# Hybrid layer: state-space scan, gated convolution, memory attention, output projection

A Trainium2 kernel in Tile, and a series of changes to it. Each change is traced through the code, then its result is given.

The kernel processes 2048 tokens in four blocks of 512. For each block `prep` normalises and transposes the input, `proj` multiplies it by slices of `w_in`, and Python generators interleave the state-space, convolution, gate and attention branches before `outproj` (`outproj_last` for the last block) multiplies by `w_out`, adds the residual and normalises. Float32 operands of the projections are split into a high and a low float32r half, and `mm3` forms three matmuls from them on the tensor engine, accumulating in PSUM. The vector, scalar and GpSimd engines do the elementwise work, and DMAs issued from `nc.sync` move data to and from DRAM. Tile pools with a few slots per tag hold the working data; Tile tracks reads and writes, makes the semaphores, and delays a tile's first write until a slot of its tag is released.

## The inputs

The reference program's inputs, by name, type and shape:

~~~text
x: float32 [1, 2048, 1024]
mem: float32 [1, 256, 1024]
norm_g: float32 [1, 1024]
w_in: float32 [1, 1024, 2816]
ssm_lam_re: float32 [1, 24, 64]
ssm_lam_im: float32 [1, 24, 64]
ssm_b_re: float32 [1, 24, 64, 16]
ssm_b_im: float32 [1, 24, 64, 16]
ssm_c_re: float32 [1, 24, 16, 64]
ssm_c_im: float32 [1, 24, 16, 64]
ssm_d: float32 [1, 384]
ssm_log_dt: float32 [1, 24]
w_glu: float32 [1, 384, 384]
b_glu: float32 [1, 384]
conv_w: float32 [1, 3, 384]
conv_b: float32 [1, 384]
mem_norm_g: float32 [1, 1024]
w_mem_kv: float32 [1, 1024, 512]
w_out: float32 [1, 1024, 1024]
final_norm_g: float32 [1024]
~~~

## The kernel

This version passes the check below.

~~~python
import math
from contextlib import ExitStack
import concourse.bass as bass
import concourse.tile as tile
from concourse import mybir
from concourse.masks import make_identity
from concourse._compat import with_exitstack
F32 = mybir.dt.float32
F32R = mybir.dt.float32r
AF = mybir.ActivationFunctionType
ALU = mybir.AluOpType
AX = mybir.AxisListType
P = 128
SEQ = 2048
DM = 1024
KT = DM // P
WS = 384
WM = 256
NG = 24
NST = 64
NH = 16
NMEM = 256
HEADS = 4
TCH = 8
NQ = 4
QL = SEQ // NQ
XB, WB = 2, 3
NCH = QL // TCH
GB = 6
NB = NG // GB
TW = 512
SWAP = [(i + 16) % 32 for i in range(32)]
EPS = 1e-6
MAGIC = 12582912.0
C_AIN, C_AG, C_CIN, C_CB, C_CC, C_CG, C_Q, C_QG = 0, 384, 768, 1152, 1536, 1920, 2304, 2560
@with_exitstack
def hymba_layer_kernel(
    ctx: ExitStack,
    tc: tile.TileContext,
    x, mem, norm_g, w_in, lam_re, lam_im, b_re, b_im, c_re, c_im, ssm_d, log_dt,
    w_glu, b_glu, conv_w, conv_b, mem_norm_g, w_mem_kv, w_out, final_norm_g,
    out,
):
    nc = tc.nc
    V, S, G, T = nc.vector, nc.scalar, nc.gpsimd, nc.tensor
    xs = x[0]
    const = ctx.enter_context(tc.tile_pool(name="const", bufs=1))
    wst = ctx.enter_context(tc.tile_pool(name="wst", bufs=2))
    wsl = ctx.enter_context(tc.tile_pool(name="wsl", bufs=WB))
    kvp = ctx.enter_context(tc.tile_pool(name="kvp", bufs=1))
    hnp = ctx.enter_context(tc.tile_pool(name="hnp", bufs=1))
    xst = ctx.enter_context(tc.tile_pool(name="xst", bufs=XB))
    stab = ctx.enter_context(tc.tile_pool(name="stab", bufs=2))
    swk = ctx.enter_context(tc.tile_pool(name="swk", bufs=2))
    tmp = ctx.enter_context(tc.tile_pool(name="tmp", bufs=1))
    sml = ctx.enter_context(tc.tile_pool(name="sml", bufs=2))
    dram = ctx.enter_context(tc.tile_pool(name="dram", bufs=1, space=bass.MemoryType.DRAM))
    ps_mm = ctx.enter_context(tc.tile_pool(name="ps_mm", bufs=3, space=bass.MemoryType.PSUM))
    ps_tr = ctx.enter_context(tc.tile_pool(name="ps_tr", bufs=2, space=bass.MemoryType.PSUM))
    ps_po = ctx.enter_context(tc.tile_pool(name="ps_po", bufs=1, space=bass.MemoryType.PSUM))
    ps_ss = ctx.enter_context(tc.tile_pool(name="ps_ss", bufs=2, space=bass.MemoryType.PSUM))
    def f32(ap):
        return ap.bitcast(F32)
    def tt(o, a, b, op, e=V):
        e.tensor_tensor(o, a, b, op)
    def mm3(ps, lh, ll, rh, rl, first, last, **kw):
        T.matmul(ps, lh, rh, start=first, stop=False, **kw)
        T.matmul(ps, lh, rl, start=False, stop=False, **kw)
        T.matmul(ps, ll, rh, start=False, stop=last, **kw)
    def split(hi, lo, src, e=V):
        S.copy(hi, src)
        tt(lo, src, f32(hi), ALU.subtract, e)
    def row_rstd(ss, n, tag, name):
        v, r, a, r2 = (sml.tile([P, n], F32, tag=f"{tag}{z}", name=f"{name}{z}") for z in "vrao")
        V.tensor_scalar(v, ss, 1.0 / DM, EPS, ALU.mult, ALU.add)
        tt(r, v, mhalf[:, :n], ALU.pow, G)
        tt(a, r, r, ALU.mult)
        tt(a, a, v, ALU.mult)
        V.tensor_scalar(a, a, -0.5, 1.5, ALU.mult, ALU.add)
        tt(r2, r, a, ALU.mult)
        return r2
    def sumsq(xt, ss, junk):
        S.activation(junk, xt, AF.Square, accum_out=ss)
    ident = const.tile([P, P], F32, name="ident")
    make_identity(nc, ident)
    mhalf = const.tile([P, 4], F32, name="mhalf")
    V.memset(mhalf, -0.5)
    ng_b = const.tile([P, DM], F32, name="ng_b")
    fg_b = const.tile([P, DM], F32, name="fg_b")
    cw = const.tile([P, 3, 3], F32, name="cw")
    cb = const.tile([P, 3], F32, name="cb")
    bg = const.tile([P, 3], F32, name="bg")
    a_dram = dram.tile([NQ, WS, QL], F32, name="a_dram")
    g_dram = dram.tile([NQ, WS, QL], F32, name="g_dram")
    t_dram = dram.tile([NB, P, GB * TW], F32, name="t_dram")
    def load_small():
        with nc.allow_non_contiguous_dma(reason="small vectors"):
            for k in range(3):
                nc.sync.dma_start(cw[:, :, k], conv_w[0, k].rearrange("(t p) -> p t", p=P))
            nc.sync.dma_start(cb, conv_b[0].rearrange("(t p) -> p t", p=P))
            nc.sync.dma_start(bg, b_glu[0].rearrange("(t p) -> p t", p=P))
        V.tensor_scalar_mul(bg, bg, 0.5)
    def wtile(src, rows, cols, name, e=G, dst=None):
        kt = rows // P
        st = wst.tile([P, kt, cols], F32, tag="ws", name=name + "_st")
        nc.sync.dma_start(st, src.rearrange("(k p) n -> p k n", p=P))
        if isinstance(dst, bass.AP):
            sl = dst
        else:
            sl = (dst or wsl).tile([P, 2, kt, cols], F32R, tag="wl", name=name)
        split(sl[:, 0], sl[:, 1], st, e)
        return sl
    def rows_T(xt, dst, o, name):
        for h in range(2):
            pt = ps_tr.tile([P, 4, P], F32, tag="tr", name=f"{name}_{h}")
            for k in range(4):
                T.transpose(pt[:, k, :], xt[:, (4 * h + k) * P:(4 * h + k + 1) * P], ident)
            ks = slice(4 * h, 4 * h + 4)
            split(dst[0][:, ks, o], dst[1][:, ks, o], pt)
            yield
    rot = const.tile([P, 2, NG], F32, name="rot")
    rho = const.tile([P, NG], F32, name="rho")
    phs, php = ExitStack(), ExitStack()
    sconst = phs.enter_context(tc.tile_pool(name="sconst", bufs=1))
    pro = php.enter_context(tc.tile_pool(name="pro", bufs=1, side="right"))
    sst, late = {}, {}
    def st_(name, shape=(P, NG)):
        return sconst.tile(list(shape), F32, name="s_" + name)
    sgn = st_("sgn", (P, 1))
    L1, L2 = (st_(q, (P, TCH, NG)) for q in ("L1", "L2"))
    A1, A2 = (st_(q, (P, TCH + 1, NG)) for q in ("A1", "A2"))
    U1 = st_("U1", (P, 2, NG, 16))
    Uw = st_("Uw", (P, 2, 2, NG))
    B1, B2, C1, C2, R0 = (st_(q, (P, NG, NH)) for q in ("B1", "B2", "C1", "C2", "R0"))
    Dg = st_("Dg", (NH, NG, NH))
    Kp = st_("Kp", (NH, GB, 15 * NH))
    def ssm_prologue():
        def jt(name, shape=(P, NG), dtype=F32):
            return pro.tile(list(shape), dtype, tag="j_" + name, name="j_" + name)
        lam_ = jt("lam_", (NG, 2, NST))
        for z, src in enumerate((lam_re, lam_im)):
            nc.sync.dma_start(lam_[:, z, :], src[0])
        ldt = jt("ldt")
        nc.sync.dma_start(ldt, log_dt[0].partition_broadcast(P))
        b1, b2, bt, bo = (jt(q, (P, NG, NH)) for q in ("b1", "b2", "bt", "bo"))
        perm = jt("perm", (P, P))
        V.tensor_copy(perm.rearrange("p (k d i) -> p k d i", k=4, d=2), ident.rearrange("p (d k i) -> p k d i", k=4, d=2))
        def to_order(dst, src, nm):
            pt = ps_tr.tile([P, NG * NH], F32, tag="tr", name="tr_" + nm)
            T.matmul(pt, perm, src, start=True, stop=True)
            S.copy(dst, pt)
        yield
        lamn = jt("lamn", (NG, 2, 4, 2, 16))
        for d in range(2):
            V.tensor_copy(lamn[:, :, :, d, :], lam_.rearrange("g z (k i) -> g z k i", k=4))
        lam2 = jt("lam2", (P, 2, NG))
        pt = ps_tr.tile([P, 2, NG], F32, tag="tr", name="tr_lam")
        for z in range(2):
            T.transpose(pt[:, z, :], lamn[:, z].rearrange("g k d i -> g (k d i)"), ident[:NG, :NG])
        V.tensor_copy(lam2, pt)
        lr, li = lam2[:, 0, :], lam2[:, 1, :]
        pat = jt("pat", (P, P))
        V.memset(pat, 1.0)
        V.memset(pat.rearrange("p (k d i) -> p k d i", k=4, d=2)[:, :, 1, :], -1.0)
        tt(pat, pat, ident, ALU.mult)
        V.tensor_reduce(sgn, pat, AX.X, ALU.add)
        yield
        def expf(o, xin):
            xc, n, r, a, z, p2 = (jt(f"e{q}") for q in ("x", "n", "r", "a", "z", "p"))
            bits = jt("ebits", dtype=mybir.dt.int32)
            V.tensor_scalar(xc, xin, -120.0, 89.0, ALU.max, ALU.min)
            V.tensor_scalar(n, xc, 1.4426950408889634, MAGIC, ALU.mult, ALU.add)
            V.tensor_scalar(n, n, MAGIC, None, ALU.subtract)
            V.tensor_scalar(p2, n, -127.0, 127.0, ALU.max, ALU.add)
            V.tensor_scalar(bits, p2, 8388608.0, None, ALU.mult)
            p2 = bits.bitcast(F32)
            V.scalar_tensor_tensor(r, n, -0.693359375, xc, ALU.mult, ALU.add)
            V.scalar_tensor_tensor(r, n, 2.12194440e-4, r, ALU.mult, ALU.add)
            V.tensor_scalar(a, r, 1.9875691500e-4, None, ALU.mult)
            for c in (1.3981999507e-3, 8.3334519073e-3, 4.1665795894e-2, 1.6666665459e-1):
                V.scalar_tensor_tensor(a, a, c, r, ALU.add, ALU.mult)
            tt(z, r, r, ALU.mult)
            V.scalar_tensor_tensor(a, a, 5.0000001201e-1, z, ALU.add, ALU.mult)
            tt(a, a, r, ALU.add)
            V.scalar_tensor_tensor(o, a, 1.0, p2, ALU.add, ALU.mult)
        dt, th, mg, rad = (jt(q) for q in ("dt", "th", "mg", "rad"))
        expf(dt, ldt)
        yield
        tt(th, li, dt, ALU.mult)
        tt(mg, lr, dt, ALU.mult)
        expf(rad, mg)
        yield
        ph = jt("ph", (P, 2, TCH, NG))
        phc, phs_ = ph[:, 0], ph[:, 1]
        n, k, r, z, sp, cp, ak, ck, sk, q1, q2 = (jt(f"t{q}") for q in range(11))
        V.tensor_scalar(n, th, 2.0 / math.pi, MAGIC, ALU.mult, ALU.add)
        V.tensor_scalar(n, n, MAGIC, None, ALU.subtract)
        V.scalar_tensor_tensor(r, n, -1.5703125, th, ALU.mult, ALU.add)
        V.scalar_tensor_tensor(r, n, -4.837512969970703125e-4, r, ALU.mult, ALU.add)
        V.scalar_tensor_tensor(r, n, -7.54978995489188216e-8, r, ALU.mult, ALU.add)
        V.tensor_scalar(k, n, 0.25, MAGIC, ALU.mult, ALU.add)
        V.tensor_scalar(k, k, MAGIC, None, ALU.subtract)
        V.scalar_tensor_tensor(k, k, -4.0, n, ALU.mult, ALU.add)
        tt(z, r, r, ALU.mult)
        V.tensor_scalar(sp, z, -1.9515295891e-4, 8.3321608736e-3, ALU.mult, ALU.add)
        tt(sp, sp, z, ALU.mult)
        V.scalar_tensor_tensor(sp, sp, -1.6666654611e-1, z, ALU.add, ALU.mult)
        tt(sp, sp, r, ALU.mult)
        tt(sp, sp, r, ALU.add)
        yield
        V.tensor_scalar(cp, z, 2.443315711809948e-5, -1.388731625493765e-3, ALU.mult, ALU.add)
        tt(cp, cp, z, ALU.mult)
        V.scalar_tensor_tensor(cp, cp, 4.166664568298827e-2, z, ALU.add, ALU.mult)
        V.scalar_tensor_tensor(cp, cp, -0.5, z, ALU.add, ALU.mult)
        V.tensor_scalar(cp, cp, 1.0, None, ALU.add)
        V.scalar_tensor_tensor(ak, k, -1.0, k, ALU.mult, ALU.max)
        V.tensor_scalar(ck, ak, -1.0, 1.0, ALU.mult, ALU.add)
        V.tensor_scalar(sk, ak, -1.0, 2.0, ALU.mult, ALU.add)
        tt(sk, sk, k, ALU.mult)
        tt(q1, cp, ck, ALU.mult)
        tt(q2, sp, sk, ALU.mult)
        tt(phc[:, 0, :], q1, q2, ALU.subtract)
        tt(q1, sp, ck, ALU.mult)
        tt(q2, cp, sk, ALU.mult)
        tt(phs_[:, 0, :], q1, q2, ALU.add)
        yield
        def bc(ap, w):
            return ap.unsqueeze(1).broadcast_to([P, w, NG])
        def cmul(o, a, b, w):
            u, v = (jt(f"u{z_}", (P, 2, TCH, NG))[:, :, :w] for z_ in range(2))
            b2 = [b[:, z_].unsqueeze(1).unsqueeze(2).broadcast_to([P, 2, w, NG]) for z_ in range(2)]
            tt(u, a, b2[0], ALU.mult)
            tt(v, a, b2[1], ALU.mult)
            tt(o[:, 0], u[:, 0], v[:, 1], ALU.subtract)
            tt(o[:, 1], u[:, 1], v[:, 0], ALU.add)
        rp = jt("rp", (P, TCH, NG))
        V.tensor_copy(rp[:, 0, :], rad)
        for w in (1, 2, 4):
            cmul(ph[:, :, w:2 * w], ph[:, :, 0:w], ph[:, :, w - 1], w)
            tt(rp[:, w:2 * w], rp[:, 0:w], bc(rp[:, w - 1, :], w), ALU.mult)
        V.tensor_copy(rho, rp[:, TCH - 1, :])
        yield
        lre = jt("lre", (P, TCH + 1, NG))
        V.memset(lre[:, 0, :], 1.0)
        V.memset(A2[:, 0, :], 0.0)
        tt(lre[:, 1:], rp, phc, ALU.mult)
        fl = lambda a: a.rearrange("p k g -> p (k g)")
        V.scalar_tensor_tensor(fl(A2[:, 1:]), fl(rp), -1.0, fl(phs_), ALU.mult, ALU.mult)
        V.tensor_scalar(A1, lre, sgn, None, ALU.mult)
        for t in range(TCH):
            S.copy(L1[:, t, :], lre[:, TCH - 1 - t, :])
            S.activation(L2[:, t, :], A2[:, TCH - 1 - t, :], AF.Copy, scale=sgn)
        yield
        def renorm(a):
            v, u = jt("n1", (P, 2, NG)), jt("n2")
            tt(v, a, a, ALU.mult)
            tt(u, v[:, 0], v[:, 1], ALU.add)
            V.tensor_scalar(u, u, -0.5, 1.5, ALU.mult, ALU.add)
            tt(a, a, u.unsqueeze(1).broadcast_to([P, 2, NG]), ALU.mult)
        Ub = U1.rearrange("p z g b -> p z b g")
        V.memset(Ub[:, 0, 0, :], 1.0)
        V.memset(Ub[:, 1, 0, :], 0.0)
        V.tensor_copy(Ub[:, :, 1, :], ph[:, :, TCH - 1, :])
        renorm(Ub[:, :, 1, :])
        for w in (2, 4, 8):
            h = w // 2
            cmul(Ub[:, :, w:w + 1], Ub[:, :, h:h + 1], Ub[:, :, h, :], 1)
            renorm(Ub[:, :, w, :])
            cmul(Ub[:, :, w + 1:2 * w], Ub[:, :, 1:w], Ub[:, :, w, :], w - 1)
            yield
        prev = Ub[:, :, 8, :]
        for w in range(2):
            cmul(Uw[:, :, w:w + 1], prev.unsqueeze(2), prev, 1)
            renorm(Uw[:, :, w, :])
            prev = Uw[:, :, w, :]
        V.tensor_scalar(U1[:, 1], U1[:, 1], sgn, None, ALU.mult)
        V.tensor_scalar(Uw[:, 1], Uw[:, 1], sgn, None, ALU.mult)
        V.tensor_copy(rot, U1[:, :, :, 1])
        yield
        nr, den, fr, fi, fis, fin, li_b = (jt(q) for q in ("nr", "den", "fr", "fi", "fis", "fin", "lib"))
        V.tensor_scalar(nr, lre[:, 1, :], 1.0, None, ALU.subtract)
        V.tensor_scalar(li_b, A2[:, 1, :], -1.0, None, ALU.mult)
        tt(den, lr, lr, ALU.mult)
        tt(q1, li, li, ALU.mult)
        tt(den, den, q1, ALU.add)
        V.reciprocal(den, den)
        tt(q1, nr, lr, ALU.mult)
        tt(q2, li_b, li, ALU.mult)
        tt(q1, q1, q2, ALU.add)
        tt(fr, q1, den, ALU.mult)
        tt(q1, li_b, lr, ALU.mult)
        tt(q2, nr, li, ALU.mult)
        tt(q1, q1, q2, ALU.subtract)
        tt(fi, q1, den, ALU.mult)
        V.tensor_scalar(fis, fi, sgn, None, ALU.mult)
        V.tensor_scalar(fin, fis, -1.0, None, ALU.mult)
        yield
        def bh(ap):
            return ap.unsqueeze(2).broadcast_to([P, NG, NH])
        with nc.allow_non_contiguous_dma(reason="64 byte rows of small parameters"):
            for bd, (s1, s2) in ((b1, (b_re, b_im)), (b2, (b_im, b_re))):
                for half, src in enumerate((s1, s2)):
                    nc.sync.dma_start(bo[half * 64:half * 64 + 64], src[0].rearrange("g p h -> p g h"))
                to_order(bd.rearrange("p g h -> p (g h)"), bo.rearrange("p g h -> p (g h)"), "b")
        yield
        tt(B1, b1, bh(fr), ALU.mult)
        tt(bt, b2, bh(fin), ALU.mult)
        tt(B1, B1, bt, ALU.add)
        yield
        tt(B2, b2, bh(fr), ALU.mult)
        tt(bt, b1, bh(fis), ALU.mult)
        tt(B2, B2, bt, ALU.add)
        yield
        for cdst, (sa, sb) in ((C1, (c_re, c_im)), (C2, (c_im, c_re))):
            cn = jt("cn", (P, 3, 2, NST))
            for z_, src in enumerate((sa, sb)):
                nc.sync.dma_start(cn[:, :, z_, :], src[0].rearrange("(t g) h p -> (g h) t p", t=3))
            pt = ps_tr.tile([P, 3, P], F32, tag="tr", name="tr_c")
            for t in range(3):
                T.transpose(pt[:, t, :], cn[:, t].rearrange("q z p -> q (z p)"), ident)
            V.tensor_copy(bo.rearrange("p (t g) h -> p t (g h)", t=3), pt)
            to_order(cdst.rearrange("p g h -> p (g h)"), bo.rearrange("p g h -> p (g h)"), "c")
            yield
        V.tensor_scalar(R0, C1, sgn, None, ALU.mult)
        dd = jt("dd", (NH, NG))
        with nc.allow_non_contiguous_dma(reason="small vector"):
            nc.sync.dma_start(dd, ssm_d[0].rearrange("(g h) -> h g", h=NH))
        tt(Dg, ident[:NH, :NH].unsqueeze(1).broadcast_to([NH, NG, NH]),
           dd.unsqueeze(2).broadcast_to([NH, NG, NH]), ALU.mult)
        G.memset(Kp[:, :, 0:7 * NH], 0.0)
    def sections(tb):
        v = tb.rearrange("p (g z n) -> p g z n", g=GB, z=4)
        return dict(M=v[:, :, 0], R=v[:, :, 1], T=v[:, :, 2], E=v[:, :, 3].rearrange("p g (z c) -> p g z c", z=2))
    def new_table(b, q):
        return stab.tile([P, GB * TW], F32, tag="tb", name=f"tb{q}{b}")
    def gen_table(tb, b):
        gs = slice(b * GB, (b + 1) * GB)
        s = sections(tb)
        v4 = tb.rearrange("p (g z h t) -> p g z h t", g=GB, z=4, t=TCH)
        def lam_b(ap, d0):
            return ap[:, d0:d0 + TCH, gs].rearrange("p d g -> p g d").unsqueeze(2).broadcast_to([P, GB, NH, TCH])
        def bc_d(ap):
            return ap[:, gs, :].unsqueeze(3).broadcast_to([P, GB, NH, TCH])
        Bt, tA, tB = v4[:, :, 0], v4[:, :, 2], v4[:, :, 3]
        R = s["R"].rearrange("p g (h t) -> p g h t", t=TCH)
        tt(Bt, lam_b(L1, 0), bc_d(B1), ALU.mult)
        tt(tA, lam_b(L2, 0), bc_d(B2), ALU.mult)
        tt(Bt, Bt, tA, ALU.add)
        tt(R, lam_b(A1, 1), bc_d(C1), ALU.mult, G)
        tt(tB, lam_b(A2, 1), bc_d(C2), ALU.mult, G)
        tt(R, R, tB, ALU.add, G)
        yield
        for x_ in range(2):
            pt = ps_tr.tile([P, 3, P], F32, tag="tr", name=f"tr_m{b}{x_}")
            for g in range(3):
                T.transpose(pt[:, g, :], Bt[:, 3 * x_ + g].rearrange("p h t -> p (h t)"), ident)
            S.copy(s["M"][:, 3 * x_:3 * x_ + 3], pt)
        yield
        for x_ in range(2):
            kp = ps_tr.tile([P, 3, P], F32, tag="tr", name=f"ps_k{b}{x_}")
            for g in range(3):
                gg = 3 * x_ + g
                T.matmul(kp[:NH, g, 0:NH], B1[:, b * GB + gg, :], R0[:, b * GB + gg, :], start=True, stop=True)
                T.matmul(kp[:NH, g, NH:], B1[:, b * GB + gg, :], R[:, gg, :, 0:TCH - 1].rearrange("p h t -> p t h"),
                         start=True, stop=True)
            xs_ = slice(3 * x_, 3 * x_ + 3)
            tt(Kp[:, xs_, 7 * NH:8 * NH], kp[:NH, :, 0:NH], Dg[:, b * GB + 3 * x_:b * GB + 3 * x_ + 3, :], ALU.add)
            V.tensor_copy(Kp[:, xs_, 8 * NH:], kp[:NH, :, NH:])
        Tq = tb.rearrange("p (g z n) -> p g z n", g=GB, z=4)[:, :, 3]
        for j in range(TCH):
            nc.sync.dma_start(Tq[j::TCH], Kp[:, :, (TCH - 1 - j) * NH:(TCH - 1 - j) * NH + P])
        yield
        S.copy(s["T"].rearrange("p g (h t) -> p g h t", t=TCH), Tq.rearrange("p g (t h) -> p g h t", t=TCH))
        E = s["E"]
        V.tensor_copy(E[:, :, 0, 0:16], U1[:, 0, gs, :])
        V.tensor_copy(E[:, :, 1, 0:16], U1[:, 1, gs, :])
        for wi, w in enumerate((16, 32)):
            cw_, sw_ = (Uw[:, z, wi, gs].unsqueeze(2).unsqueeze(3).broadcast_to([P, GB, 2, w]) for z in range(2))
            t1, t2 = (swk.tile([P, GB, 2, 32], F32, tag=n_, bufs=n2, name=f"{n_}e{b}{wi}")[:, :, :, :w]
                      for n_, n2 in (("m1", 2), ("m2", 1)))
            tt(t1, E[:, :, :, :w], cw_, ALU.mult)
            tt(t2, E[:, :, :, :w], sw_, ALU.mult)
            tt(E[:, :, 0, w:2 * w], t1[:, :, 0], t2[:, :, 1], ALU.subtract)
            tt(E[:, :, 1, w:2 * w], t1[:, :, 1], t2[:, :, 0], ALU.add)
        yield
        nc.sync.dma_start(t_dram[b], tb)
        yield
    st0 = [swk.tile([P, NG], F32, tag=f"st{z}", name=f"st{z}") for z in range(2)]
    for z in range(2):
        V.memset(st0[z], 0.0)
    sst["s"] = st0
    def ain(q):
        for t in range(3):
            ps = proj(q, C_AIN + t * P, f"ai{t}")
            a_ = swk.tile([P, QL], F32, tag="ain", bufs=2, name=f"ain{q}{t}")
            S.copy(a_, ps)
            nc.sync.dma_start(a_dram[q, t * P:(t + 1) * P], a_)
            yield
    def ssm(q):
        pgt = swk.tile([P, NG, NCH], F32, tag="pg", bufs=1, name=f"pg{q}")
        nc.sync.dma_start(pgt, a_dram[q].rearrange("(g h) (t c) -> (h t) g c", h=NH, t=TCH))
        s_in, z_in = sst["s"]
        s_out, z_out = (swk.tile([P, NG], F32, tag=f"st{z}", name=f"st{z}{q}") for z in range(2))
        sst["s"] = (s_out, z_out)
        gv = g_dram[q].rearrange("(g h) (t c) -> (h t) g c", h=NH, t=TCH)
        tabs, vp = {}, {}
        def wk(tag, nm, shape=(P, GB, NCH), bufs=1):
            return swk.tile(list(shape), F32, tag=tag, bufs=bufs, name=f"{tag}{q}{nm}")
        def fl(a):
            return a.rearrange("p g c -> p (g c)")
        def table(b):
            tb = new_table(b, q)
            if q == 0:
                yield from gen_table(tb, b)
            else:
                nc.sync.dma_start(tb, t_dram[b])
            tabs[b] = sections(tb)
        def vmm(b):
            vps = ps_ss.tile([P, GB, NCH], F32, tag="ss", name=f"ps_v{q}{b}")
            for g in range(GB):
                T.matmul(vps[:, g, :], tabs[b]["M"][:, g], pgt[:, b * GB + g, :], start=True, stop=True)
            vp[b] = vps
        yield from table(0)
        vmm(0)
        yield
        for b in range(NB):
            s = tabs[b]
            E0, E1 = s["E"][:, :, 0], s["E"][:, :, 1]
            gs = slice(b * GB, (b + 1) * GB)
            vps = vp.pop(b)
            m1, m2 = wk("m1", b, bufs=2), wk("m2", b)
            V.stream_shuffle(fl(m2), fl(vps), SWAP)
            tt(m1, vps, E0, ALU.mult)
            tt(m2, m2, E1, ALU.mult)
            tt(m1, m1, m2, ALU.add)
            W = wk("W", b)
            for g in range(GB):
                gi = b * GB + g
                V.tensor_tensor_scan(W[:, g], rho[:, gi:gi + 1].broadcast_to([P, NCH]), m1[:, g],
                                     z_in[:, gi:gi + 1], ALU.mult, ALU.add)
            m2 = wk("m2", f"{b}w")
            V.stream_shuffle(fl(m2), fl(W), SWAP)
            sC = wk("sC", b, (P, GB, NCH + 1), 2)
            V.tensor_copy(sC[:, :, 0:1], s_in[:, gs].unsqueeze(2))
            tt(W, W, E0, ALU.mult)
            tt(m2, m2, E1, ALU.mult)
            tt(sC[:, :, 1:], W, m2, ALU.subtract)
            V.tensor_copy(s_out[:, gs].unsqueeze(2), sC[:, :, NCH:])
            yield
            if b + 1 < NB:
                yield from table(b + 1)
                vmm(b + 1)
                yield
            yps = ps_ss.tile([P, GB, NCH], F32, tag="ss", name=f"ps_y{q}{b}")
            for g in range(GB):
                T.matmul(yps[:, g], s["T"][:, g], pgt[:, b * GB + g, :], start=True, stop=False)
                T.matmul(yps[:, g], s["R"][:, g], sC[:, g, 0:NCH], start=False, stop=True)
            yield
            gq, ge = wk("m1", f"{b}g", bufs=2), wk("ge", b, bufs=2)
            S.activation(gq, yps, AF.Square, scale=math.sqrt(0.044715))
            V.scalar_tensor_tensor(gq, gq, 1.0, yps, ALU.add, ALU.mult)
            S.activation(gq, gq, AF.Tanh, scale=math.sqrt(2.0 / math.pi))
            V.scalar_tensor_tensor(ge, gq, 1.0, yps, ALU.add, ALU.mult)
            nc.sync.dma_start(gv[:, gs, :], ge)
            yield
        if q + 1 < NQ:
            t1, t2 = (swk.tile([P, NG], F32, tag=f"zt{z}", name=f"zt{z}{q}") for z in range(2))
            V.stream_shuffle(t1, s_out, SWAP)
            tt(t1, t1, rot[:, 1], ALU.mult)
            tt(t2, s_out, rot[:, 0], ALU.mult)
            tt(z_out, t2, t1, ALU.subtract)
    xq = xs.rearrange("(q c i u) d -> q u c i d", q=NQ, c=NCH, u=2)
    oq = out[0].rearrange("(q c i u) d -> q u c i d", q=NQ, c=NCH, u=2)
    hns = {}
    def load_x(xt, q, i):
        for u in range(2):
            nc.sync.dma_start(xt[u * NCH:(u + 1) * NCH], xq[q, u, :, i])
    x0 = [xst.tile([P, DM], F32, tag="x", name=f"x0{i}") for i in range(2)]
    x0b = stab.tile([P, GB * TW], F32, tag="tb", name="x0b")
    x0 += [x0b[:, i * DM:(i + 1) * DM] for i in range(2)]
    def prep(q):
        hn = hnp.tile([P, 2, KT, QL], F32R, tag="hn", name=f"hn{q}")
        hns[q] = hn
        for i in range(4):
            nm = f"q{q}{i}"
            xt = x0.pop(0) if q == 0 else xst.tile([P, DM], F32, tag="x", name="x" + nm)
            if q > 0:
                load_x(xt, q, i)
            ss = sml.tile([P, 1], F32, tag="ssx", name="ss" + nm)
            sumsq(xt.rearrange("p (k c) -> p k c", k=KT), ss, hn[:, 1, :, i * P:(i + 1) * P])
            r = row_rstd(ss, 1, "rx", nm)
            V.scalar_tensor_tensor(xt, xt, r, ng_b, ALU.mult, ALU.mult)
            yield from rows_T(xt, (hn[:, 0], hn[:, 1]), slice(i * P, (i + 1) * P), "tr" + nm)
    def proj(q, c0, nm, e=G):
        w = wtile(w_in[0, :, c0:c0 + P], DM, P, f"w{nm}{q}", e)
        ps = ps_mm.tile([P, QL], F32, tag="mm", name=f"ps{nm}{q}")
        hn = hns[q]
        for k in range(KT):
            mm3(ps, w[:, 0, k, :], w[:, 1, k, :], hn[:, 0, k, :], hn[:, 1, k, :], k == 0, k == KT - 1)
        return ps
    def gate2(ps, tag, nm, bufs=1, pool=None):
        t_ = tmp.tile([P, QL], F32, tag="th", name="th" + nm)
        S.activation(t_, ps, AF.Tanh, scale=0.5)
        u_ = (pool or tmp).tile([P, QL], F32, tag=tag, bufs=bufs, name="u" + nm)
        V.scalar_tensor_tensor(u_, t_, 1.0, ps, ALU.add, ALU.mult)
        return u_
    carry = [None] * 3
    yv = {}
    def conv(q, t):
        if t == 0:
            yv["conv"] = late["yc"].tile([P, 2, 3, QL], F32R, tag="yc", name=f"yconv{q}")
        y_conv = yv["conv"]
        ps = proj(q, C_CIN + t * P, f"ci{t}")
        ci = tmp.tile([P, QL], F32, tag="ci", name=f"ci{q}{t}")
        S.copy(ci, ps)
        yield
        ps = proj(q, C_CC + t * P, f"cc{t}")
        ue = tmp.tile([P, TCH + 2, NCH], F32, tag="ue", name=f"ue{q}{t}")
        tt(ue[:, 2:].rearrange("p i c -> p (i c)"), ps, ci, ALU.mult)
        V.tensor_copy(ue[:, 0:2, 1:], ue[:, TCH:, :NCH - 1])
        if q == 0:
            V.memset(ue[:, 0:2, 0:1], 0.0)
        else:
            V.tensor_copy(ue[:, 0:2, 0:1], carry[t])
        cr = sml.tile([P, 2, 1], F32, tag=f"cr{t}", name=f"cr{q}{t}")
        V.tensor_copy(cr, ue[:, TCH:, NCH - 1:])
        carry[t] = cr
        yc = tmp.tile([P, QL], F32, tag="ci", name=f"ycv{q}{t}")
        sh = lambda b: ue[:, b:b + TCH].rearrange("p i c -> p (i c)")
        S.activation(yc, sh(0), AF.Identity, bias=cb[:, t:t + 1], scale=cw[:, t, 0:1])
        V.scalar_tensor_tensor(yc, sh(1), cw[:, t, 1:2], yc, ALU.mult, ALU.add)
        V.scalar_tensor_tensor(yc, sh(2), cw[:, t, 2:3], yc, ALU.mult, ALU.add)
        yield
        ps = proj(q, C_CB + t * P, f"cb{t}")
        V.scalar_tensor_tensor(yc, yc, 0.5, ps, ALU.mult, ALU.mult)
        yield
        ps = proj(q, C_CG + t * P, f"cg{t}")
        u_ = gate2(ps, "u", f"c{q}{t}")
        tt(u_, yc, u_, ALU.mult)
        split(y_conv[:, 0, t, :], y_conv[:, 1, t, :], u_, G if t < 2 else V)
        yield
    def agate(q):
        yv["ua"] = []
        for t in range(3):
            ps = proj(q, C_AG + t * P, f"ag{t}")
            yv["ua"].append(gate2(ps, f"ua{t}", f"a{q}{t}", 1))
            yield
    def interleave(main, side, rate, start=0):
        acc = 0.0
        for n_, _ in enumerate(main):
            if n_ >= start:
                acc += rate
                while acc >= 1.0:
                    acc -= 1.0
                    next(side, None)
        for _ in side:
            pass
    def merge(a, b, rate):
        acc = 0.0
        for _ in a:
            yield
            acc += rate
            while acc >= 1.0:
                acc -= 1.0
                if next(b, 0) is None:
                    yield
        yield from b
    def chain(*gens):
        for g_ in gens:
            yield from g_
    kd = kvp.tile([P, 2, 2, NMEM], F32R, name="kd")
    vd = kvp.tile([P, 2, 2, HEADS, P], F32R, name="vd")
    def memory_kv():
        G.memset(f32(vd), 0.0)
        nc.sync.dma_start(fg_b, mem_norm_g[0].partition_broadcast(P))
        mnt = [late["big"].tile([P, KT, NMEM], F32R, tag=f"big{z}", name=f"mnt{z}") for z in range(2)]
        for i in range(2):
            mt = xst.tile([P, DM], F32, tag="x", name=f"m{i}")
            nc.sync.dma_start(mt, mem[0, i * P:(i + 1) * P, :])
            ss = sml.tile([P, 1], F32, tag="ssx", name=f"mss{i}")
            sumsq(mt.rearrange("p (k c) -> p k c", k=KT), ss, mnt[1][:, :, i * P:(i + 1) * P])
            r = row_rstd(ss, 1, "rx", f"m{i}")
            V.scalar_tensor_tensor(mt, mt, r, fg_b, ALU.mult, ALU.mult)
            yield from rows_T(mt, mnt, slice(i * P, (i + 1) * P), f"trm{i}")
        for j in range(2):
            wk = wtile(w_mem_kv[0, :, j * P:(j + 1) * P], DM, P, f"wk{j}")
            ps = ps_mm.tile([P, 512], F32, tag="mm", name=f"psk{j}")[:, :NMEM]
            for k in range(KT):
                mm3(ps, wk[:, 0, k, :], wk[:, 1, k, :], mnt[0][:, k, :], mnt[1][:, k, :], k == 0, k == KT - 1)
            split(kd[:, 0, j], kd[:, 1, j], ps)
            yield
        nc.sync.dma_start(fg_b, final_norm_g.partition_broadcast(P))
        wv = [wtile(w_mem_kv[0, hh * 512:(hh + 1) * 512, WM:2 * WM], 512, WM, f"wv{hh}") for hh in range(2)]
        for mt_ in range(2):
            ps = ps_mm.tile([P, 512], F32, tag="mm", name=f"psv{mt_}")[:, :WM]
            o = slice(mt_ * P, (mt_ + 1) * P)
            for k in range(KT):
                w = wv[k // 4]
                mm3(ps, mnt[0][:, k, o], mnt[1][:, k, o], w[:, 0, k % 4, :], w[:, 1, k % 4, :], k == 0, k == KT - 1)
            pv = ps.rearrange("m (h d) -> m h d", d=64)
            for s in range(2):
                dh, dl = (vd[:, z, mt_, s::2, s * 64:(s + 1) * 64] for z in range(2))
                split(dh, dl, pv[:, s::2, :])
            yield
    def qproj(q):
        yv["qh"], yv["uq"] = [], []
        for j in range(2):
            ps = proj(q, C_Q + j * P, f"q{j}")
            qh = late["att"].tile([P, 2, QL], F32R, tag="qh", bufs=2, name=f"qh{q}{j}")
            S.activation(qh[:, 0], ps, AF.Copy, scale=0.125)
            V.scalar_tensor_tensor(qh[:, 1], ps, 0.125, f32(qh[:, 0]), ALU.mult, ALU.subtract)
            yv["qh"].append(qh)
            yield
        for j in range(2):
            ps = proj(q, C_QG + j * P, f"qg{j}")
            yv["uq"].append(gate2(ps, f"uq{j}", f"q{q}{j}", 1, late["att"]))
            yield
    def attention(q, j):
        qh = yv["qh"][j]
        if j == 0:
            yv["pe"] = late["big"].tile([P, 2, 1024], F32, tag="big0", name=f"pe{q}")
            yv["pT"] = late["big"].tile([P, 2, 2, QL], F32R, tag="big1", name=f"pT{q}")
        pes = []
        for ip in range(2):
            sps = [ps_tr.tile([P, 2, NMEM], F32, tag="tr", name=f"sps{q}{j}{ip}{h}") for h in range(2)]
            for a in range(2):
                o_ = slice((2 * ip + a) * P, (2 * ip + a + 1) * P)
                for zq, zk in ((0, 0), (0, 1), (1, 0)):
                    for h in range(2):
                        rr = slice(h * 64, h * 64 + 64)
                        T.matmul(sps[h][:, a], qh[rr, zq, o_], kd[rr, zk, j], start=zq + zk == 0, stop=zq == 1)
            nm_ = sml.tile([P, 2, 2], F32, tag="nm", name=f"nm{q}{j}{ip}")
            sm = sml.tile([P, 2, 2], F32, tag="sm", name=f"sm{q}{j}{ip}")
            pe = yv["pe"][:, ip].rearrange("p (a h m) -> p a h m", a=2, h=2)
            for h in range(2):
                V.tensor_reduce(nm_[:, :, h], sps[h], AX.X, ALU.max, negate=True)
                for a in range(2):
                    S.activation(pe[:, a, h], sps[h][:, a], AF.Exp, bias=nm_[:, a, h:h + 1], accum_out=sm[:, a, h:h + 1])
            yield
            V.reciprocal(sm, sm)
            for a in range(2):
                for h in range(2):
                    V.tensor_scalar(pe[:, a, h], pe[:, a, h], sm[:, a, h:h + 1], None, ALU.mult)
                pes.append(pe[:, a])
            yield
        po = ps_po.tile([P, QL], F32, tag="po", name=f"po{q}{j}")
        for h in range(2):
            for mt_ in range(2):
                pt = ps_tr.tile([P, 4, P], F32, tag="tr", name=f"trp{q}{j}{h}{mt_}")
                for i in range(4):
                    T.transpose(pt[:, i, :], pes[i][:, h, mt_ * P:(mt_ + 1) * P], ident)
                pT = yv["pT"][:, mt_]
                split(pT[:, 0], pT[:, 1], pt.rearrange("p i c -> p (i c)"))
                vh, vl = vd[:, 0, mt_, 2 * j + h], vd[:, 1, mt_, 2 * j + h]
                mm3(po, vh, vl, pT[:, 0], pT[:, 1], h == 0 and mt_ == 0, h == 1 and mt_ == 1)
                yield
        if j == 0:
            yv["mem"] = late["ym"].tile([P, 2, 2, QL], F32R, tag="ym", name=f"ymem{q}")
        u_ = yv["uq"][j]
        V.scalar_tensor_tensor(u_, po, 0.5, u_, ALU.mult, ALU.mult)
        split(yv["mem"][:, 0, j, :], yv["mem"][:, 1, j, :], u_, G)
        yield
    def glu(q):
        ty = stab.tile([P, 3 * 2 * QL], F32, tag="tb", name=f"yssm{q}")
        y_ssm = ty.bitcast(F32R).rearrange("p (z t n) -> p z t n", z=2, t=3)
        yv["ssm"] = y_ssm
        us = yv["ua"]
        for t in range(3):
            gr = swk.tile([P, QL], F32, tag="ain", bufs=2, name=f"gr{q}{t}")
            nc.sync.dma_start(gr, g_dram[q, t * P:(t + 1) * P])
            split(y_ssm[:, 0, t], y_ssm[:, 1, t], gr)
            yield
        gt = swk.tile([P, 3, QL], F32, tag="pg", bufs=1, name=f"gt{q}")
        for m in range(3):
            w = wtile(w_glu[0, :, m * P:(m + 1) * P], WS, P, f"wg{q}{m}", G, late["wg"])
            ps = ps_ss.tile([P, QL], F32, tag="ss", name=f"psg{q}{m}")
            for k in range(3):
                mm3(ps, w[:, 0, k, :], w[:, 1, k, :], y_ssm[:, 0, k, :], y_ssm[:, 1, k, :], k == 0, k == 2)
            t_ = gt[:, m % 2]
            S.activation(t_, ps, AF.Tanh, bias=bg[:, m:m + 1], scale=0.25)
            g2 = gt[:, 2]
            tt(g2, f32(y_ssm[:, 0, m, :]), f32(y_ssm[:, 1, m, :]), ALU.add, G)
            V.scalar_tensor_tensor(g2, t_, 1.0, g2, ALU.add, ALU.mult)
            V.scalar_tensor_tensor(us[m], g2, 0.125, us[m], ALU.mult, ALU.mult)
            yield
        for m in range(3):
            split(y_ssm[:, 0, m, :], y_ssm[:, 1, m, :], us[m])
        yield
    yk = [("ssm", 0), ("ssm", 1), ("ssm", 2), ("conv", 0), ("conv", 1), ("mem", 0), ("mem", 1), ("conv", 2)]
    rows = [0, 1, 2, 3, 4, 6, 7, 5]
    def omm(ps, i, kh, w, first):
        o_ = slice(i * P, (i + 1) * P)
        for k in range(4):
            nm, kk = yk[4 * kh + k]
            kr = rows[4 * kh + k] - 4 * kh
            mm3(ps, yv[nm][:, 0, kk, o_], yv[nm][:, 1, kk, o_], w[:, 0, kr, :], w[:, 1, kr, :],
                first and k == 0, kh == 1 and k == 3, skip_group_check=True)
    def residual(q):
        h = [late["big"].tile([P, 2, DM], F32, tag=f"big{z}", name=f"h{q}{z}") for z in range(2)]
        for z in range(2):
            for u in range(2):
                nc.sync.dma_start(h[z][u * NCH:(u + 1) * NCH], xq[q, u][:, 2 * z:2 * z + 2])
        return h
    def wout(q, n_, kh, pool=None):
        return wtile(w_out[0, kh * 512:(kh + 1) * 512, n_ * 256:(n_ + 1) * 256], 512, 256, f"wo{q}{n_}{kh}", G, pool)
    def outproj(q):
        h = residual(q)
        for n_ in range(4):
            ns = slice(n_ * 256, (n_ + 1) * 256)
            pss = [ps_mm.tile([P, 2, 256], F32, tag="mm", name=f"po{q}{n_}{b}") for b in range(2)]
            for kh in range(2):
                w = wout(q, n_, kh)
                for i in range(4):
                    omm(pss[i // 2][:, i % 2, :], i, kh, w, kh == 0 and i % 2 == 0)
                    yield
            for b in range(2):
                hb = h[b][:, :, ns]
                tt(hb, pss[b], hb, ALU.add)
        jc = yv["conv"].rearrange("p z t n -> p (z t n)")
        ss = sml.tile([P, 4], F32, tag="ssf", name=f"ssf{q}")
        for i in range(4):
            sumsq(h[i // 2][:, i % 2], ss[:, i:i + 1], jc[:, (i % 2) * DM:(i % 2 + 1) * DM])
        r = row_rstd(ss, 4, "rf", f"f{q}")
        for i in range(4):
            hi_ = h[i // 2][:, i % 2]
            V.scalar_tensor_tensor(hi_, hi_, r[:, i:i + 1], fg_b, ALU.mult, ALU.mult)
            for u in range(2):
                nc.sync.dma_start(oq[q, u, :, i], hi_[u * NCH:(u + 1) * NCH])
        yield
    def outproj_last(q):
        h = residual(q)
        hw = hnp.tile([P, 2, KT, QL], F32R, tag="hn", name="hw")
        hwv = hw.rearrange("p z k n -> p (z k n)").rearrange("p (s z k n) -> p s z k n", s=4, z=2, k=4)
        ws = [[wout(q, n_, kh, hwv[:, 2 * (n_ - 2) + kh] if n_ > 1 else None) for kh in range(2)] for n_ in range(4)]
        ss, jk = (sml.tile([P, 4, 4], F32, tag=t_, bufs=1, name=t_) for t_ in ("ssl", "ssk"))
        def finish(i, nss):
            V.tensor_reduce(jk[:, i, 0:1], ss[:, i, 0:nss], AX.X, ALU.add)
            r = row_rstd(jk[:, i, 0:1], 1, f"rl{i}", f"fl{i}")
            for hh in range(2):
                cs = slice(hh * 512, (hh + 1) * 512)
                hi_ = h[i // 2][:, i % 2, cs]
                V.scalar_tensor_tensor(hi_, hi_, r, fg_b[:, cs], ALU.mult, ALU.mult)
                for u in range(2):
                    nc.sync.dma_start(oq[q, u, :, i, cs], hi_[u * NCH:(u + 1) * NCH])
        junk = late["att"].tile([P, 2, QL], F32R, tag="qh", bufs=2, name="junk")
        for n_ in range(4):
            ns = slice(n_ * 256, (n_ + 1) * 256)
            ps = ps_mm.tile([P, 2, 256], F32, tag="mm", name=f"po{q}{n_}")
            for kh in range(2):
                for i in range(2):
                    omm(ps[:, i, :], i, kh, ws[n_][kh], kh == 0 and i == 0)
            tt(h[0][:, :, ns], ps, h[0][:, :, ns], ALU.add)
            for i in range(2):
                sumsq(h[0][:, i, ns], ss[:, i, n_:n_ + 1], f32(junk[:, 0, 0:256]))
        for i in range(2):
            finish(i, 4)
        for i in range(2, 4):
            for b in range(2):
                ns = slice(b * 512, (b + 1) * 512)
                ps = ps_mm.tile([P, 2, 256], F32, tag="mm", name=f"po{q}{i}_{b}")
                for a in range(2):
                    for kh in range(2):
                        omm(ps[:, a, :], i, kh, ws[2 * b + a][kh], kh == 0 and a == 0)
                pv = ps.rearrange("p a n -> p (a n)")
                tt(h[1][:, i - 2, ns], pv, h[1][:, i - 2, ns], ALU.add)
                sumsq(h[1][:, i - 2, ns], ss[:, i, b:b + 1], f32(junk[:, 1, :]))
            finish(i, 2)
    def open_right():
        php.close()
        for n_ in ("big", "att"):
            late[n_] = ctx.enter_context(tc.tile_pool(name=n_, bufs=1 + (n_ == "att"), side="right", reuse_waits="tile"))
    def open_left():
        phs.close()
        for n_ in ("yc", "ym", "wg"):
            late[n_] = ctx.enter_context(tc.tile_pool(name=n_, bufs=1, reuse_waits="tile"))
        load_small()
        yield
    prologue = ssm_prologue()
    warm = sml.tile([P, 1], F32, tag="warm", name="warm")
    S.activation(warm, mhalf[:, 0:1], AF.Tanh)
    load_x(x0[0], 0, 0)
    load_x(x0[1], 0, 1)
    nc.sync.dma_start(ng_b, norm_g[0].partition_broadcast(P))
    load_x(x0[2], 0, 2)
    load_x(x0[3], 0, 3)
    next(prologue)
    interleave(chain(prep(0), ain(0)), prologue, 2.0)
    open_right()
    interleave(chain(agate(0), qproj(0), memory_kv()), chain(ssm(0), open_left()), 3.0)
    interleave(chain(conv(0, 0), conv(0, 1), conv(0, 2)), merge(chain(attention(0, 0), attention(0, 1)), glu(0), 0.4), 2.5)
    for q in range(NQ):
        if q > 0:
            interleave(chain(ain(q), qproj(q), agate(q), conv(q, 0), conv(q, 1), conv(q, 2)),
                       merge(chain(attention(q, 0), attention(q, 1)), chain(ssm(q), glu(q)), 1.3), 3.2, 5)
        if q + 1 < NQ:
            interleave(outproj(q), prep(q + 1), 0.3, 2)
        else:
            outproj_last(q)
_INS = ["x", "mem", "norm_g", "w_in", "ssm_lam_re", "ssm_lam_im", "ssm_b_re", "ssm_b_im", "ssm_c_re", "ssm_c_im",
        "ssm_d", "ssm_log_dt", "w_glu", "b_glu", "conv_w", "conv_b", "mem_norm_g", "w_mem_kv", "w_out", "final_norm_g"]
_OUTS = [((1, 2048, 1024), "float32")]
def kernel(**inputs):
    import numpy as _np
    import concourse.bacc as _bacc
    import concourse.tile as _tile
    from concourse import mybir as _mybir
    from concourse.bass_utils import run_bass_kernel_spmd as _run
    nc = _bacc.Bacc("TRN2", target_bir_lowering=False, num_devices=1)
    arrays, args = {}, []
    for name in _INS:
        a = _np.ascontiguousarray(inputs[name])
        arrays[f"in_{name}_dram"] = a
        args.append(nc.dram_tensor(f"in_{name}_dram", a.shape, _mybir.dt.from_np(a.dtype), kind="ExternalInput").ap())
    for i, (shape, dtype) in enumerate(_OUTS):
        dt = _mybir.dt.from_np(_np.dtype(dtype))
        args.append(nc.dram_tensor(f"out_{i}_dram", shape, dt, kind="ExternalOutput").ap())
    with _tile.TileContext(nc, schedule_with_timeline_sim=True) as tc:
        hymba_layer_kernel(tc, *args)
    r = _run(nc, [arrays], core_ids=[0])
    got = tuple(r.results[0][f"out_{i}_dram"] for i in range(len(_OUTS)))
    return got[0]
~~~

## The check

Each version is built for the chip and then run in the instruction-level simulator with its race detector on. The run must end, and the outputs must be finite and agree with the reference within bounds. A version can fail by a data race (a PSUM bank conflict among them), a semaphore race, a deadlock, NaN or inf, wrong values, a read of memory that it has not written, or a refusal by the build. The simulator fills memory that was never written with NaN and refuses most reads of bytes that still belong to an earlier tile. Tile gives a tile its slot at its first write; tiles of one tag take their slots in the order in which the code first writes them, while other ready work may be reordered; a deadlock over slots is found when the kernel is built.

## Change 1, to the kernel above

~~~diff
--- before.py
+++ after.py
@@ -666,19 +666,19 @@
         yv["ssm"] = y_ssm
         us = yv["ua"]
         for t in range(3):
-            gr = swk.tile([P, QL], F32, tag="ain", bufs=2, name=f"gr{q}{t}")
-            nc.sync.dma_start(gr, g_dram[q, t * P:(t + 1) * P])
-            split(y_ssm[:, 0, t], y_ssm[:, 1, t], gr)
-            yield
-        gt = swk.tile([P, 3, QL], F32, tag="pg", bufs=1, name=f"gt{q}")
+            lo = y_ssm[:, 1, t]
+            nc.sync.dma_start(f32(lo), g_dram[q, t * P:(t + 1) * P])
+            S.copy(y_ssm[:, 0, t], f32(lo))
+            tt(lo, f32(lo), f32(y_ssm[:, 0, t]), ALU.subtract)
+            yield
         for m in range(3):
             w = wtile(w_glu[0, :, m * P:(m + 1) * P], WS, P, f"wg{q}{m}", G, late["wg"])
             ps = ps_ss.tile([P, QL], F32, tag="ss", name=f"psg{q}{m}")
             for k in range(3):
                 mm3(ps, w[:, 0, k, :], w[:, 1, k, :], y_ssm[:, 0, k, :], y_ssm[:, 1, k, :], k == 0, k == 2)
-            t_ = gt[:, m % 2]
+            t_ = late["att"].tile([P, QL], F32, tag="uq0", bufs=1, name=f"tg{q}{m}")
             S.activation(t_, ps, AF.Tanh, bias=bg[:, m:m + 1], scale=0.25)
-            g2 = gt[:, 2]
+            g2 = late["att"].tile([P, QL], F32, tag="uq1", bufs=1, name=f"g2{q}{m}")
             tt(g2, f32(y_ssm[:, 0, m, :]), f32(y_ssm[:, 1, m, :]), ALU.add, G)
             V.scalar_tensor_tensor(g2, t_, 1.0, g2, ALU.add, ALU.mult)
             V.scalar_tensor_tensor(us[m], g2, 0.125, us[m], ALU.mult, ALU.mult)
~~~

The change makes `glu` load `g_dram` straight into the low half of `y_ssm` and split it there, and moves its two scratch tiles from `gt` to the `uq0` and `uq1` tags of `late["att"]`. Two things are to be checked: whether `S.copy` reads `lo` before the in-place subtract overwrites it, and whether the `uq0` and `uq1` slots can be released by `attention` before `glu` needs them.

`nc.sync.dma_start(f32(lo), ...)` fills 512 columns of `y_ssm[:, 1, t]`, float32 on both sides. `S.copy(y_ssm[:, 0, t], f32(lo))` then reads `lo` and writes the high half. The subtract on `V` reads that high half, so Tile's dependency on it places the subtract behind the copy. Its input and output name the same elements in the same order, so each is read before it is replaced. The copy sees the loaded values.

Tags `uq0` and `uq1` have one 2 KiB slot each. `attention(q, 0)` ends at its ninth yield; `glu` reaches `m = 0` after the tenth attention yield for q = 0 and after the sixteenth for later q, so the readers of `uq0` precede `t_` in the code. The gate in `uq1` is still to be read by `attention(q, 1)`, so the first `g2` waits. While it waits, `glu` holds its `tb` tile, `uq0` and at most both `ps_ss` banks. Attention needs `ps_tr`, `ps_po`, `sml`, `qh`, `big` and `ym`, none of which `glu` holds, and other ready work may go ahead. Attention finishes, `uq1` is released, and `g2` is written.

Verdict: it passes the check.

Result: the version passed the check.

## Change 2, to the kernel above

~~~diff
--- before.py
+++ after.py
@@ -498,8 +498,8 @@
         for k in range(KT):
             mm3(ps, w[:, 0, k, :], w[:, 1, k, :], hn[:, 0, k, :], hn[:, 1, k, :], k == 0, k == KT - 1)
         return ps
-    def gate2(ps, tag, nm, bufs=1, pool=None):
-        t_ = tmp.tile([P, QL], F32, tag="th", name="th" + nm)
+    def gate2(ps, tag, nm, bufs=2, pool=None):
+        t_ = tmp.tile([P, QL], F32, tag="th", bufs=2, name="th" + nm)
         S.activation(t_, ps, AF.Tanh, scale=0.5)
         u_ = (pool or tmp).tile([P, QL], F32, tag=tag, bufs=bufs, name="u" + nm)
         V.scalar_tensor_tensor(u_, t_, 1.0, ps, ALU.add, ALU.mult)
~~~

The change gives the `th` tile in `gate2` two buffers and raises the function's default `bufs` for its result tile from one to two. Two things are to be checked: whether the enlarged `tmp` pool fits in SBUF beside every pool open at the same time, and whether each tag that `gate2` allocates gets the same `bufs` at all of its calls.

In KiB per partition, `wst` takes 8, `wsl` 24, `kvp` 12, `hnp` 32, `xst` 8 and `stab` 24, which is 108. `swk` adds about 22.8, `sml` 2.1 and `const` 8.9, giving 141.9. `tmp` held 14.5; a second `th` and a second `u` slot of 2 KiB each make it 18.5, so the total is 160.4. `open_right()` runs before `ssm(0)`, and `phs.close()` only after it, so `sconst` with about 21.2 is still open when `big` (16) and `att` (12) are added. The sum is 209.6, while the Trainium skill's page on SBUF gives about 208 usable. With `big` placed, fewer than 12 remain for `att`.

The tag `u` is requested only by `conv`, with the default. `agate` and `qproj` pass 1 for `ua0` to `ua2`, `uq0` and `uq1`. Every tag is therefore consistent, and `att` stays at 12.

The pools of `open_left`, `yc`, `ym` and `wg`, need 23 where `sconst` gave back 21.2, so they overflow too. `open_right` comes first, so the build stops at `att`.

Verdict: the build refuses it.

Result: the version was refused by the build.

~~~text
ValueError: Not enough space for pool "att" with 12 kb per partition, max_allocated=0 in MemoryType.SB. There was 10.25 kb per partition left
  Pool allocated at kernel.py:771
  line 818, in kernel: hymba_layer_kernel(tc, *args)
~~~

## Change 3, to the kernel above

~~~diff
--- before.py
+++ after.py
@@ -100,9 +100,9 @@
             nc.sync.dma_start(cb, conv_b[0].rearrange("(t p) -> p t", p=P))
             nc.sync.dma_start(bg, b_glu[0].rearrange("(t p) -> p t", p=P))
         V.tensor_scalar_mul(bg, bg, 0.5)
-    def wtile(src, rows, cols, name, e=G, dst=None):
+    def wtile(src, rows, cols, name, e=G, dst=None, stage=None):
         kt = rows // P
-        st = wst.tile([P, kt, cols], F32, tag="ws", name=name + "_st")
+        st = (stage or wst).tile([P, kt, cols], F32, tag="x" if stage else "ws", name=name + "_st")
         nc.sync.dma_start(st, src.rearrange("(k p) n -> p k n", p=P))
         if isinstance(dst, bass.AP):
             sl = dst
@@ -701,8 +701,9 @@
             for u in range(2):
                 nc.sync.dma_start(h[z][u * NCH:(u + 1) * NCH], xq[q, u][:, 2 * z:2 * z + 2])
         return h
-    def wout(q, n_, kh, pool=None):
-        return wtile(w_out[0, kh * 512:(kh + 1) * 512, n_ * 256:(n_ + 1) * 256], 512, 256, f"wo{q}{n_}{kh}", G, pool)
+    def wout(q, n_, kh, dst=None, st=None, e=G):
+        src = w_out[0, kh * 512:(kh + 1) * 512, n_ * 256:(n_ + 1) * 256]
+        return wtile(src, 512, 256, f"wo{q}{n_}{kh}", e, dst, st)
     def outproj(q):
         h = residual(q)
         for n_ in range(4):
@@ -731,7 +732,10 @@
         h = residual(q)
         hw = hnp.tile([P, 2, KT, QL], F32R, tag="hn", name="hw")
         hwv = hw.rearrange("p z k n -> p (z k n)").rearrange("p (s z k n) -> p s z k n", s=4, z=2, k=4)
-        ws = [[wout(q, n_, kh, hwv[:, 2 * (n_ - 2) + kh] if n_ > 1 else None) for kh in range(2)] for n_ in range(4)]
+        tw = stab.tile([P, GB * TW], F32, tag="tb", name="tw").bitcast(F32R)
+        tw = tw[:, :2 * 4 * 256].rearrange("p (z k n) -> p z k n", z=2, k=4)
+        dsts = [None, None, None, tw] + [hwv[:, z] for z in range(4)]
+        ws = [[wout(q, n_, kh, dsts[2 * n_ + kh], [None, xst][kh], V if kh else G) for kh in range(2)] for n_ in range(4)]
         ss, jk = (sml.tile([P, 4, 4], F32, tag=t_, bufs=1, name=t_) for t_ in ("ssl", "ssk"))
         def finish(i, nss):
             V.tensor_reduce(jk[:, i, 0:1], ss[:, i, 0:nss], AX.X, ALU.add)
~~~

The change lets `wtile` stage through another pool, and has `outproj_last` stage half its weights in `xst`, split those on `V`, and place one weight in a `stab` tile `tw`. Two things are to be checked: whether `tw` takes a `tb` slot other than that of the live `yv["ssm"]`, and whether each entry of `dsts` gives its weight storage that stays intact until its last `omm`.

`stab` has two `tb` slots. `glu(3)` follows `ssm(3)` in the chain and allocates `ty`, the storage of `yv["ssm"]`, which `omm` reads until the end. Whichever slot `ty` takes, the other belonged to a table of `ssm(3)`, whose last readers are the multiplications by `E0` and `E1` and the `yps` matmuls; none of them needs anything from `outproj_last`. `tw` is first written after `ty`, so it receives that other slot. Its view uses 2·4·256 = 2048 of 3072 elements.

`dsts[2 * n_ + kh]` gives None for `ws[0][0]`, `ws[0][1]` and `ws[1][0]`, which fill the three `wl` slots with no fourth request. `ws[1][1]` goes to `tw`. The other four go to `hwv[:, 0]` to `hwv[:, 3]`, disjoint ranges of 2048 in a tile of 2·8·512 = 8192 elements, whose `hn` slot is free once the projections of block 3 have read it. Each weight keeps its bytes through the i = 3 group. The staging tile in `xst` is 4·256·4 = 4096 bytes, the size of an `x` slot, and `split` on `V` computes the same low half.

Verdict: it passes the check.

Result: the version passed the check.

## Change 4, to the kernel above

~~~diff
--- before.py
+++ after.py
@@ -102,13 +102,14 @@
         V.tensor_scalar_mul(bg, bg, 0.5)
     def wtile(src, rows, cols, name, e=G, dst=None):
         kt = rows // P
-        st = wst.tile([P, kt, cols], F32, tag="ws", name=name + "_st")
-        nc.sync.dma_start(st, src.rearrange("(k p) n -> p k n", p=P))
         if isinstance(dst, bass.AP):
             sl = dst
         else:
             sl = (dst or wsl).tile([P, 2, kt, cols], F32R, tag="wl", name=name)
-        split(sl[:, 0], sl[:, 1], st, e)
+        hi, lo = sl[:, 0], sl[:, 1]
+        nc.sync.dma_start(lo, src.bitcast(F32R).rearrange("(k p) n -> p k n", p=P))
+        S.copy(hi, f32(lo))
+        tt(lo, f32(lo), f32(hi), ALU.subtract, e)
         return sl
     def rows_T(xt, dst, o, name):
         for h in range(2):
~~~

The change drops the staging tile from `wtile`, loads the weights by DMA into the low half of `sl` through float32r views, and computes the split in place. Two things are to be checked: whether the `wl` slots, now held from the load onward, can still be released in the order `outproj_last` needs, and whether `nc.sync.dma_start` may issue a transfer whose destination is float32r.

`wsl` has three slots and `outproj_last` requests four `wl` tiles; the load into the fourth, `ws[1][1]`, waits until `ws[0][0]` is released. Group n_ = 1 holds one of three `mm` banks waiting for it, while n_ = 2 and n_ = 3 finish with `hwv`. Group (i = 2, b = 0) reads `ws[0][0]` and then holds a second bank. Groups (2, 1) and (3, 0) pass into the third in turn, and (3, 0) makes the final read of `ws[0][0]`. The slot is released, so this order can be satisfied.

`lo = sl[:, 1]` is a slice of a tile declared `F32R`, and the source of the load is `src.bitcast(F32R)`. The Trainium skill's page on DMA states that a float32r source is read as float32, so a float32r destination always casts, and that casting is possible only for a DMA issued from GpSimd. This transfer is issued by `nc.sync`.

The first weight, requested by `proj(q, C_AIN + t * P, f"ai{t}")` in `ain(0)`, already reaches this line. The build stops there, before `S.copy(hi, f32(lo))` is traced.

Verdict: the build refuses it.

Result: the version was refused by the build.

~~~text
ValueError: only gpsimd can initiate dmas that cast (dtypes that differ, or float32r to float32r), but attempted to cast in_=AP(tensor=DRamTensorHandle(name='in_w_in_dram', shape=VecI64([1, 1024, 2816]), dtype=dt.float32r, base_partition=0, manual_sbuf_range=None, manual_base_name=None, donated_from=None), offset=0, ap=[[2816, 128], [360448, 8], [1, 128]], const_val=None, runtime_checks=(), dep_tracking_offset=None) to out=AP(tensor=Tile(name='wai00_568', shape=VecI64([128, 2, 8, 128]), dtype=dt.float32r, base_partition=0, manual_sbuf_range=None, manual_base_name=None, donated_from=None), offset=1024, ap=[[2048, 128], [128, 8], [1, 128]], const_val=None, runtime_checks=(), dep_tracking_offset=None)
  line 571, in chain: yield from g_
  line 395, in ain: ps = proj(q, C_AIN + t * P, f"ai{t}")
[cut]
~~~

## Change 5, to the kernel above

~~~diff
--- before.py
+++ after.py
@@ -499,7 +499,7 @@
             mm3(ps, w[:, 0, k, :], w[:, 1, k, :], hn[:, 0, k, :], hn[:, 1, k, :], k == 0, k == KT - 1)
         return ps
     def gate2(ps, tag, nm, bufs=1, pool=None):
-        t_ = tmp.tile([P, QL], F32, tag="th", name="th" + nm)
+        t_ = tmp.tile([P, QL], F32, tag="th", bufs=2, name="th" + nm)
         S.activation(t_, ps, AF.Tanh, scale=0.5)
         u_ = (pool or tmp).tile([P, QL], F32, tag=tag, bufs=bufs, name="u" + nm)
         V.scalar_tensor_tensor(u_, t_, 1.0, ps, ALU.add, ALU.mult)
~~~

The change gives the `th` tile in `gate2` two buffers where it had the pool's one. Two things are to be checked: whether the additional `[P, QL]` slot in `tmp` fits in SBUF with all pools that are open together, and whether each `t_` keeps its slot until the `V.scalar_tensor_tensor` that reads it has finished.

In KiB per partition, the pools open throughout, apart from `tmp`, are `wst` 8, `wsl` 24, `kvp` 12, `hnp` 32, `xst` 8, `stab` 24, `swk` about 22.8, `sml` 2.1 and `const` 8.9, in all 141.9. `tmp` had seven tags with 14.5, six of 2 and `ue` of 2.5; the second `th` slot makes 16.5, so the total is 158.4. Of the 208 usable, `sconst` (21.2), `big` (16) and `att` (12) bring the use to 207.6, which still fits.

`open_left` then closes `sconst` and opens `yc` (2·3·512·4 bytes, 12), `ym` (8) and `wg` (2·3·128·4 bytes, 3). With `big` and `att` still open, 158.4 + 28 + 12 + 8 is 206.4. Fewer than 2 KiB remain where `wg` needs 3.

The lifetime of `t_` is in order: `S.activation` writes it, `V.scalar_tensor_tensor` reads it, and Tile releases a slot only behind every access, so a third `th` tile waits for that read. What decides is the space, and the build stops at the pool `wg`.

Verdict: the build refuses it.

Result: the version was refused by the build.

~~~text
ValueError: Not enough space for pool "wg" with 3 kb per partition, max_allocated=0 in MemoryType.SB. There was 1.46875 kb per partition left
  Pool allocated at kernel.py:775
  line 818, in kernel: hymba_layer_kernel(tc, *args)
~~~

## Change 6, on top of change 1

~~~diff
--- before.py
+++ after.py
@@ -667,7 +667,7 @@
         us = yv["ua"]
         for t in range(3):
             lo = y_ssm[:, 1, t]
-            nc.sync.dma_start(f32(lo), g_dram[q, t * P:(t + 1) * P])
+            nc.sync.dma_start(lo, g_dram[q, t * P:(t + 1) * P].bitcast(F32R))
             S.copy(y_ssm[:, 0, t], f32(lo))
             tt(lo, f32(lo), f32(y_ssm[:, 0, t]), ALU.subtract)
             yield
@@ -696,10 +696,10 @@
             mm3(ps, yv[nm][:, 0, kk, o_], yv[nm][:, 1, kk, o_], w[:, 0, kr, :], w[:, 1, kr, :],
                 first and k == 0, kh == 1 and k == 3, skip_group_check=True)
     def residual(q):
-        h = [late["big"].tile([P, 2, DM], F32, tag=f"big{z}", name=f"h{q}{z}") for z in range(2)]
-        for z in range(2):
-            for u in range(2):
-                nc.sync.dma_start(h[z][u * NCH:(u + 1) * NCH], xq[q, u][:, 2 * z:2 * z + 2])
+        big = late["big"].tile([P, 4 * DM], F32, tag="big", name=f"h{q}")
+        h = big.rearrange("p (i d) -> p i d", i=4)
+        for u in range(2):
+            nc.sync.dma_start(h[u * NCH:(u + 1) * NCH], xq[q, u])
         return h
     def wout(q, n_, kh, pool=None):
         return wtile(w_out[0, kh * 512:(kh + 1) * 512, n_ * 256:(n_ + 1) * 256], 512, 256, f"wo{q}{n_}{kh}", G, pool)
@@ -714,7 +714,7 @@
                     omm(pss[i // 2][:, i % 2, :], i, kh, w, kh == 0 and i % 2 == 0)
                     yield
             for b in range(2):
-                hb = h[b][:, :, ns]
+                hb = h[:, 2 * b:2 * b + 2, ns]
                 tt(hb, pss[b], hb, ALU.add)
         jc = yv["conv"].rearrange("p z t n -> p (z t n)")
         ss = sml.tile([P, 4], F32, tag="ssf", name=f"ssf{q}")
~~~

The change loads `y_ssm`'s low half through float32r views on both sides of the DMA and makes `residual` return one `[P, 4, DM]` view of a tile tagged `big`. Two things are to be checked: whether `nc.sync.dma_start` may issue a transfer with a float32r destination, and whether every use of `h` in `outproj` and `outproj_last` indexes the returned layout.

`lo = y_ssm[:, 1, t]` is a float32r view of `ty`, and the load now pairs it with `g_dram[q, t * P:(t + 1) * P].bitcast(F32R)`. By the Trainium skill's page on DMA a float32r source is read as float32, so a float32r destination always casts, and only a DMA issued from GpSimd may cast. The line issues from `nc.sync`. Matching the names of the two dtypes does not make the transfer a plain copy, and the build refuses it at t = 0 of `glu(0)`.

`residual` returns `h` as 128 by 4 by 1024. The residual addition in `outproj` was rewritten to `h[:, 2 * b:2 * b + 2, ns]`, but `sumsq(h[i // 2][:, i % 2], ...)` still begins with `h[i // 2]`, which now selects a partition. In `outproj_last`, `h[0][:, :, ns]` puts three subscripts on the two remaining dims. These are further faults.

`glu(0)` is traced in the `interleave` call with `conv(0, 0)`, which stands ahead of `for q in range(NQ):`, where `outproj` is first called. The DMA is therefore the fault met first.

Verdict: the build refuses it.

Result: the version was refused by the build.

~~~text
ValueError: only gpsimd can initiate dmas that cast (dtypes that differ, or float32r to float32r), but attempted to cast in_=AP(tensor=Tile(name='g_dram_112', shape=VecI64([4, 384, 512]), dtype=dt.float32r, base_partition=0, manual_sbuf_range=None, manual_base_name=None, donated_from=None), offset=0, ap=[[512, 128], [1, 512]], const_val=None, runtime_checks=(), dep_tracking_offset=None) to out=AP(tensor=Tile(name='yssm0_1699', shape=VecI64([128, 3072]), dtype=dt.float32r, base_partition=0, manual_sbuf_range=None, manual_base_name=None, donated_from=None), offset=1536, ap=[[3072, 128], [1, 512]], const_val=None, runtime_checks=(), dep_tracking_offset=None)
  line 790, in hymba_layer_kernel: interleave(chain(conv(0, 0), conv(0, 1), conv(0, 2)), merge(chain(attention(0, 0), attention(0, 1)), glu(0), 0.4), 2.5)
[cut]
~~~

## Change 7, on top of change 3

~~~diff
--- before.py
+++ after.py
@@ -732,10 +732,7 @@
         h = residual(q)
         hw = hnp.tile([P, 2, KT, QL], F32R, tag="hn", name="hw")
         hwv = hw.rearrange("p z k n -> p (z k n)").rearrange("p (s z k n) -> p s z k n", s=4, z=2, k=4)
-        tw = stab.tile([P, GB * TW], F32, tag="tb", name="tw").bitcast(F32R)
-        tw = tw[:, :2 * 4 * 256].rearrange("p (z k n) -> p z k n", z=2, k=4)
-        dsts = [None, None, None, tw] + [hwv[:, z] for z in range(4)]
-        ws = [[wout(q, n_, kh, dsts[2 * n_ + kh], [None, xst][kh], V if kh else G) for kh in range(2)] for n_ in range(4)]
+        ws = [[wout(q, n_, kh, hwv[:, 2 * (n_ - 2) + kh] if n_ > 1 else None) for kh in range(2)] for n_ in range(4)]
         ss, jk = (sml.tile([P, 4, 4], F32, tag=t_, bufs=1, name=t_) for t_ in ("ssl", "ssk"))
         def finish(i, nss):
             V.tensor_reduce(jk[:, i, 0:1], ss[:, i, 0:nss], AX.X, ALU.add)
~~~

The change removes `tw` and `dsts` from `outproj_last` and builds `ws` with four weights in `wsl` and four in `hwv`, all with default staging and split engine. Two things are to be checked: whether the positional `hwv` argument reaches `dst` in `wout` and `wtile`, and whether four weights can pass through the three `wl` slots given the order in which `omm` reads them.

`wout(q, n_, kh, dst=None, st=None, e=G)` takes the `hwv` slice as its fourth positional argument, `dst`, and passes `e, dst, st` to `wtile` in the order of its parameters. `stage` is None, so staging uses `wst` with tag `ws`, and `isinstance(dst, bass.AP)` selects the slice. `2 * (n_ - 2) + kh` runs over 0 to 3, four disjoint ranges of 2048 elements in `hw`.

The other four weights have tag `wl` with three slots, so `ws[1][1]` waits for the release of `ws[0][0]`, whose readers are group n_ = 0 and groups (i = 2, b = 0) and (3, 0). `ps_mm` has three `mm` slots, first written in code order. Group 0 completes. Group 1 holds one slot waiting for `ws[1][1]`. Groups 2 and 3 complete from `hwv`, its stages passing through the second `ws` slot if the first holds that of `ws[1][1]`. Group (2, 0) reads `ws[0][0]` and then holds a second bank. Group (2, 1) completes in the third, and (3, 0) follows it there and reads `ws[0][0]` for the last time. The slot is released and `ws[1][1]` is written.

Verdict: it passes the check.

Result: the version passed the check.
